# A change to a kernel

A Trainium2 kernel in raw Bass for eight cores. Each change is traced through the code before it is run; then its result is given, and at the end why.

## The inputs

From the reference program:

~~~python
D_MODEL = 1024
BATCH = 1
SEQ = 512
DEPTH = 1
RWKV_HEAD_DIM = 64
RWKV_WIDTH = D_MODEL // 2
RWKV_HEADS = RWKV_WIDTH // RWKV_HEAD_DIM
RWKV_DECAY_LORA = 64
RWKV_AAA_LORA = 64
RWKV_GATE_LORA = 128
RWKV_LN_EPS = 64e-5
HGRN_HEAD_DIM = 128
HGRN_WIDTH = D_MODEL // 2
HGRN_HEADS = HGRN_WIDTH // HGRN_HEAD_DIM
HGRN_VALUE_DIM = HGRN_WIDTH // HGRN_HEADS
HGRN_CHUNK = 64
F_FLOOR = 1e-30
MLA_HEADS = 8
MLA_Q_RANK = D_MODEL // 4
MLA_KV_RANK = D_MODEL // 8
MLA_NOPE_DIM = 64
MLA_ROPE_DIM = 32
MLA_V_DIM = 64
MLA_WIDTH = MLA_HEADS * MLA_V_DIM
MLA_SCALE = (MLA_NOPE_DIM + MLA_ROPE_DIM) ** -0.5
Q_BLOCK = 128
ROPE_THETA = 10000.0
NEG_BIG = -1e30
N_BRANCHES = 3
D_FF = 2816
CONV_WIDTH = 3
NORM_EPS = 1e-6
RW_SIZES = (RWKV_WIDTH, RWKV_WIDTH, RWKV_WIDTH, RWKV_DECAY_LORA, RWKV_AAA_LORA, RWKV_GATE_LORA)
HG_SIZES = (HGRN_WIDTH, HGRN_WIDTH, HGRN_WIDTH, HGRN_WIDTH)
MLA_SIZES = (MLA_Q_RANK, MLA_KV_RANK, MLA_ROPE_DIM)
RW_COLS = sum(RW_SIZES)
~~~

The reference program's inputs, by name, type and shape, before any split over the cores:

~~~text
x: float32 [1, 512, 1024]
c: float32 [1, 1024]
positions: int32 [1, 512]
ada_w: float32 [1, 1024, 6144]
ada_b: float32 [1, 6144]
w_in: float32 [1, 1024, 7328]
rwkv_mu: float32 [1, 1792]
rwkv_w0: float32 [1, 512]
rwkv_w2: float32 [1, 64, 512]
rwkv_a0: float32 [1, 512]
rwkv_a2: float32 [1, 64, 512]
rwkv_g2: float32 [1, 128, 512]
rwkv_k_k: float32 [1, 512]
rwkv_k_a: float32 [1, 512]
rwkv_r_k: float32 [1, 8, 64]
rwkv_ln_w: float32 [1, 512]
rwkv_ln_b: float32 [1, 512]
hgrn_lb: float32 [1, 512]
hgrn_norm_w: float32 [1, 128]
mla_q_norm_w: float32 [1, 256]
mla_w_uq: float32 [1, 256, 768]
mla_kv_norm_w: float32 [1, 128]
mla_w_ukv: float32 [1, 128, 1024]
branch_proj_a: float32 [1, 512, 1024]
branch_proj_b: float32 [1, 512, 1024]
branch_proj_c: float32 [1, 512, 1024]
w_out: float32 [1, 1024, 1024]
ffn_w_up: float32 [1, 1024, 5632]
ffn_conv_w: float32 [1, 3, 5632]
ffn_conv_b: float32 [1, 5632]
ffn_w_down: float32 [1, 2816, 1024]
final_norm_w: float32 [1024]
~~~

## The kernel

This version passes the check below. Parts that the changes do not touch are left out, as marked.

~~~python
from contextlib import ExitStack
import numpy as np
import concourse.bass as bass
from concourse import mybir
F32 = mybir.dt.float32
F32R = mybir.dt.float32r
I32 = mybir.dt.int32
ALU = mybir.AluOpType
ACT = mybir.ActivationFunctionType
AX = mybir.AxisListType
CORES = 8
P = 128
T = 512
D = 1024
KD = D // P
FF = 2816
NF = FF // P
W = P
W0 = T - W
OWN = T // CORES
# ... lines 21 to 26 stand in the diff
CHUNKS = T // CH
HG = 4
ML = 8
NOPE, ROPE = 64, 32
QK = NOPE + ROPE
MLA_SCALE = QK ** -0.5
NORM_EPS, RWKV_EPS = 1e-6, 64e-5
RW_COL, HG_COL, ML_COL, GATE_COL = 0, 1792, 3840, 4256
# ... lines 35 to 40 left out
def make_constants():
# ... lines 42 to 47 left out
    for n in (2, 4, 8, 16, 32):
        first = [x for x in range(CH) if (x // n) % 2 == 0]
        levels.append(np.array([[float((tt % CH // (2 * n) == x // (2 * n)) and (tt // n) % 2 == 1) for x in first]
                                for tt in range(P)], np.float32))
    c["level"] = np.concatenate(levels, 1)
# ... lines 53 to 61 stand in the diff
    hg = []
    for n in (1, 2, 4, 8, 16, 32, 64):
        second = [x for x in range(P) if (x // n) % 2 == 1]
        hg.append(np.array([[int((ss // (2 * n) == x // (2 * n)) and (ss // n) % 2 == 0) for x in second]
                            for ss in range(P)], np.int32))
    c = {k: c[k] for k in ("ident", "ones", *c)}
# ... lines 68 to 73 left out
def plan(a):
    groups, tiles = [], []
    kt = lambda w: w.rearrange("(k p) n -> p k n", p=P)
    ada, win, wo = kt(a["ada_w"][0]), kt(a["w_in"][0]), kt(a["w_out"][0])
    up, down = kt(a["ffn_w_up"][0]), kt(a["ffn_w_down"][0])
    proj = [kt(a[f"branch_proj_{b}"][0]) for b in "abc"]
# ... lines 80 to 91 left out
    for c0, names in ((1536, (12, 13)), (512, (4, 5)), (768, (6, 7)), (0, (0, 1)), (256, (2, 3)), (1024, (8, 9)),
                      (1280, (10, 11))):
        g = group("in", [(win[:, :, c0:c0 + 256], 0, 256)], KD, 256)
        tiles += [("rw_window" if x == 13 or x < 4 else "rw", x, g, (P * m, P * m + P)) for m, x in enumerate(names)]
    def gate(i):
        tiles.append(("gate", i, halves_of_k(win, GATE_COL + 512 * i, 512), (0, 512)))
# ... lines 98 to 100 left out
        tiles.append(("ada", g, g, (0, 256)))
# ... lines 102 to 105 left out
            tiles.append(("mod", g, g, (0, 256)))
# ... lines 107 to 124 left out
    tiles.append(("cq", 0, g, (0, P)))
    one_mod()
    tiles.append(("cq", 1, g, (P, 2 * P)))
    c0 = ML_COL + 256
    g = group("in", [(win[:, :, c0:c0 + 160], 0, 160), (win[:, :, c0 + 144:c0 + 160], 160, 16),
                        (win[:, :, c0 + 128:c0 + 144], 176, 16)], KD, 192)
    tiles.extend([("ckv", 0, g, (0, P)), ("kr", 0, g, (P, 192))])
# ... lines 132 to 134 left out
        for half in range(2):
            g = group("raw", [(proj[b][:, :, 512 * half:512 * (half + 1)], 0, 512)], 4, 512)
            tiles.append(("proj", 2 * b + half, g, (0, 512)))
    for half in range(2):
# ... lines 139 to 143 left out
        tiles.append(("up", t, g - 1, (0, 512)))
# ... lines 145 to 147 left out
def trunk(nc, a, out):
    groups, tiles = plan(a)
    ctx = ExitStack()
    with ctx:
        def sb(name, shape, dt=F32, c=ctx):
            return c.enter_context(nc.sbuf_tensor(name, shape, dt))
        sems = {}
        def sem(name):
            if name not in sems:
                sems[name] = ctx.enter_context(nc.semaphore(name))
            return sems[name]
# ... lines 159 to 166 left out
        late = sb("late", [P, 24, T])
        const = sb("const", [P, CONST_F.shape[1]])
        consti = sb("consti", [P, 7, CH], I32)
        vec = sb("vec", [P, V_ROWS])
        convv = sb("convv", [P, 2, 88])
        mod = sb("mod", [P, 48])
        condw = sb("condw", [P, KD, 32])
        small = sb("small", [P, 96])
# ... lines 175 to 182 stand in the diff
        ps = [banks[:, b, :] for b in range(8)]
        def cst(name):
            lo, hi = CONST_AT[name]
            return const[:, lo:hi]
        ident = cst("ident")
        ones = cst("ones")
        heads = cst("heads")
        def col(row, n=1):
            return vec[:, row:row + n]
        def flat(v):
# ... lines 193 to 199 stand in the diff
        LAST = small[:, 32:40]
        HALO_VALID = small[:, 64:65]
        xtok = flat(arena[:, 0:8, :]).rearrange("p (a d) -> p a d", a=4)
# ... lines 203 to 211 left out
        K, V, DEC, AA, KK = (arena[:, 4 * i:4 * i + 4, :] for i in range(5))
        R, YV = four(20), four(21)
# ... lines 214 to 217 left out
        LORA, LW = arena[:, 28, :], arena[:, 29, :]
        TM = arena[:, 28, :].rearrange("p (h q t) -> p h q t", h=2, q=PAIRS)
# ... lines 220 to 228 left out
        QT, GL = ar_space[:, 1280:1408], ar_space[:, 1408:1536]
# ... lines 230 to 234 left out
        HZ, HV, HQ, HOG = K, AA, four(16), four(22)
# ... lines 236 to 241 left out
        HVT = arena[:, 30:34, :].rearrange("p h (c t) -> p h c t", c=4)
        HKT = flat(arena[:, 34:37, :]).rearrange("p (h c t) -> p h c t", h=HG, c=3)
# ... lines 244 to 246 left out
        SUF = flat(arena[:, 41:44, :]).rearrange("p (h t) -> p h t", h=HG)
# ... lines 248 to 255 left out
        SIN, COS, ANG, RED = (PAD[:, i, :] for i in range(4))
        KHD, VM = late[:, 0:8, :], late[:, 8:12, :]
# ... lines 258 to 272 stand in the diff
        units = [i for i, t in enumerate(tiles) if t[0] in ("rw", "f", "i", "ckv", "kr")]
        unit_of = {i: u for u, i in enumerate(units)}
        ada_no = {g: n for n, g in enumerate([g for g, x in enumerate(groups) if x[0] == "ada"])}
        G_TAIL = next(t[2] for t in tiles if t[0] == "out")
        G_UP = next(t[2] for t in tiles if t[0] == "up")
# ... lines 278 to 286 left out
        for i, (kind, arg, g, cols) in enumerate(tiles):
# ... lines 288 to 312 left out
        for i, (kind, arg, g, cols) in enumerate(tiles):
            last_tile[g] = i if kind != "mod" else last_tile[g]
# ... lines 315 to 323 left out
        def by_k(g):
            nk, n = groups[g][2], groups[g][3]
            return slot[g][:, 0:nk * n].rearrange("p (k n) -> p k n", k=nk)
        def split_part(buf, u, i):
            m0, m1 = tiles[i][3]
            return buf[:, u % 2, 0:KD * (m1 - m0)].rearrange("p (k n) -> p k n", k=KD)
# ... lines 330 to 342 stand in the diff
        unit_pair = {units[u]: units[u - 1] for u in range(1, len(units)) if tiles[units[u]][2] == tiles[units[u - 1]][2]}
        first_step = {}
        for n, (i, k, _) in enumerate(FILL):
            first_step.setdefault(i, first_step.get(unit_pair.get(i), n))
# ... lines 347 to 351 left out
        def _(sp):
            rows = [("ada_b", V_ADA, 48), ("rwkv_mu", V_MU, 14), ("rwkv_w0", V_W0, 4), ("rwkv_a0", V_A0, 4),
# ... lines 354 to 356 left out
            def load(g):
                kind, parts, nk, n = groups[g]
                if reuse.get(g):
                    sp.wait_ge(sem(reuse[g][0]), reuse[g][1])
                for src, off, w in parts:
                    sp.dma_start(by_k(g)[:, :, off:off + w], src).then_inc(sem(landed[g][0]), 16)
            early = MOD_ORDER
            for name, r0, n in rows:
                sp.dma_start(vrows[r0:r0 + n, :], a[name].rearrange("(r p) -> r p", p=P)).then_inc(sem("ld_vec"), 16)
            cw = a["ffn_conv_w"].rearrange("(r p) -> r p", p=P)
            sp.dma_start(crow[0:88, 0, :], cw[0:88, :]).then_inc(sem("ld_vec"), 16)
            sp.dma_start(crow[0:44, 1, :], cw[88:132, :]).then_inc(sem("ld_vec"), 16)
            sp.dma_start(crow[44:88, 1, :], a["ffn_conv_b"].rearrange("(r p) -> r p", p=P)).then_inc(sem("ld_vec"), 16)
            sp.dma_start(VROW, a["valid"].rearrange("(o t) -> o t", o=1)).then_inc(sem("ld_valid"), 16)
# ... lines 371 to 376 left out
            for g in early[2:] + list(range(len(MOD_ORDER), len(groups))):
                load(g)
                if g == g_of("rw", 4):
                    sp.wait_ge(sem("mod_row"), 1)
                    sp.dma_start(LW[0:64, :], a["rwkv_w2"][0]).then_inc(sem("ld_lora"), 16)
                    sp.dma_start(LW[64:128, :], a["rwkv_a2"][0]).then_inc(sem("ld_lora"), 16)
                    sp.dma_start(const[:, 2 * P:], a["const_f"][:, 2 * P:]).then_inc(sem("ld_const"), 16)
                if g == g_of("rw_window", 2):
# ... lines 385 to 392 stand in the diff
                if g == g_of("gate", 0) + 1:
                    sp.wait_ge(sem("hg_tail"), HG)
                    for k in range(2):
                        sp.dma_start(by_head(WUQ[:, k, :], NOPE), uq[:, k, :, 0:NOPE]).then_inc(sem("ld_mla"), 16)
                    sp.dma_start(by_head(WUK, NOPE), ukv[:, :, 0:NOPE]).then_inc(sem("ld_mla"), 16)
                    sp.dma_start(by_head(WUV, NOPE), ukv[:, :, NOPE:P]).then_inc(sem("ld_mla"), 16)
                    for k in range(2):
# ... lines 400 to 413 stand in the diff
                for i in (i for i in units if tiles[i][2] == g):
                    u = unit_of[i]
# ... lines 416 to 435 left out
        def _(pe):
            def tile_bank(i):
# ... lines 438 to 443 stand in the diff
                    strip = slice(32 * (k % 4), 32 * (k % 4) + 32)
                    q = pe.matmul(o[strip, 0:256], condw[:, k, :], by_k(g)[:, k, :], start=k < 4, stop=k >= 4)
                return q
            def products(i, k0, k1, o):
                kind, arg, g, (m0, m1) = tiles[i]
                depth = DEPTH.get(kind, KD)
                if i in unit_of:
                    u = unit_of[i]
                    hi, lo = split_part(whi, u, i), split_part(wlo, u, i)
                    if k0 == 0:
                        pe.wait_ge(sem(lowered(u)[0]), lowered(u)[1])
                    o = o[0:m1 - m0, :]
                    for k in range(k0, k1):
                        if i == 0:
                            pe.wait_ge(sem("h_split"), k + 1)
                        pe.matmul(o, hi[:, k, :], hhi[:, k, :], start=k == 0, stop=False)
                        pe.matmul(o, hi[:, k, :], hlo[:, k, :], start=False, stop=False)
                        q = pe.matmul(o, lo[:, k, :], hhi[:, k, :], start=False, stop=k == depth - 1)
                elif kind in ("rw_window", "q", "o", "cq"):
                    t0 = 0 if kind == "rw_window" else HALO
                    if k0 == 0:
                        pe.wait_ge(sem(landed[g][0]), landed[g][1])
                        pe.wait_ge(sem("h_window"), 1)
                    for k in range(k0, k1):
                        q = pe.matmul(o[:, 0:HALO + W - t0], by_k(g)[:, k, m0:m1], hwin[:, k, t0:], start=k == 0, stop=k == depth - 1)
                elif kind == "ada":
                    q = row_sums(g, o)
                elif kind == "mod":
                    pe.wait_ge(*freed(tile_at["ada", g]))
                    row = sums[:, ada_no[g] % 2, :]
                    if 12 <= ada_no[g] < 20:
# ... lines 475 to 491 stand in the diff
                    q.then_inc(sem("tile_ready"), 1)
            taken, point_no, bank = [0], [0], [None]
            def point():
                n = done_steps[point_no[0]]
                point_no[0] += 1
                for i, k0, k1 in FILL[taken[0]:n]:
                    if k0 == 0:
                        bank[0] = tile_bank(i)
                        if tiles[i][0] == "proj":
                            pe.wait_ge(sem(("rw_out", "hg_out", "oc_copied")[tiles[i][1] // 2]), (1, 1, ML)[tiles[i][1] // 2])
# ... lines 502 to 507 left out
            pe.transpose(ps[6][:, 256:344], crow[0:88, 1, :], ident[0:88, 0:88]).then_inc(sem("vec_in_psum"), 1)
            pe.wait_ge(sem("ld_valid"), 16)
            pe.matmul(ps[7], ones[0:1, :], VROW, start=True, stop=True).then_inc(sem("vec_in_psum"), 1)
# ... lines 511 to 569 left out
            for j in range(RW_TILES):
# ... lines 571 to 615 left out
                for l, n in enumerate((2, 4, 8, 16, 32)):
                    for p in range(PAIRS):
                        for h in range(2):
                            for c in range(2):
                                first = TM[half_of(c), h, p, :].rearrange("p (b w n) -> p b w n", w=2, n=n)[:, :, 0, :]
# ... lines 621 to 664 left out
                for p in range(PAIRS):
                    for part in range(3):
                        for h in range(2):
                            for c in range(2):
                                rows, hs, b = half_of(c), half_of(h), ps[4 + c]
# ... lines 670 to 705 left out
            def hgrn_turn(n):
# ... lines 707 to 715 left out
                src, chunks = (HV, 4) if n < HG else (SUF, 3)
# ... lines 717 to 798 left out
            pe.wait_ge(sem("rope_keys"), ML - 1)
# ... lines 800 to 817 left out
            for h in range(ML):
                turn_probs(h)
                if h + 2 < ML:
                    score(h + 2)
                point()
                if h:
# ... lines 824 to 857 stand in the diff
            for t in range(NF // 2):
                g = G_DOWN + t
                pe.wait_ge(sem(landed[g][0]), landed[g][1])
# ... lines 861 to 869 stand in the diff
            def link(ins):
                steps[0] += 1
                ins.then_inc(sem("act_chain"), 1)
                act.wait_ge(sem("act_chain"), steps[0])
            staged = [0]
            N_UNITS_RW = sum(i < N_RW for i in units) + 2
            def stage(upto):
                while staged[0] <= min(upto, len(units) - 1):
# ... lines 878 to 884 left out
                    act.activation(split_part(whi, u, i), by_k(g)[:, :, m0:m1], ACT.Copy).then_inc(sem("w_hi"), 1)
# ... lines 886 to 892 left out
            def read_out(i):
                kind, arg = tiles[i][0], tiles[i][1]
# ... lines 895 to 898 left out
                if kind == "ada":
                    act.activation(sums[:, ada_no[arg] % 2, :], b[:, 0:256], ACT.Copy).then_inc(sem(f"bank_free{i % 2}"), 1)
                    return
                if kind == "f" or kind == "i":
                    act.wait_ge(sem("rw_hats"), arg + 1)
                    q = act.activation((HZ if kind == "f" else HV)[:, arg, :], b, ACT.Copy)
                elif kind == "q" or kind == "o":
# ... lines 906 to 912 stand in the diff
                elif kind == "ckv":
                    act.wait_ge(sem("bonus_ready"), 1)
                    q = act.activation(CKV, b, ACT.Copy)
                else:
                    act.activation(KR[0:32, :], b[0:32, :], ACT.Copy)
# ... lines 918 to 939 left out
            act.activation(LAST, col(V_C, 8), ACT.Sigmoid).then_inc(sem("small_read"), 1)
            act.wait_ge(sem("small_set"), 1)
            act.activation(X_ROOT, X_SQ, ACT.Sqrt, bias=EPS, scale=1.0 / D).then_inc(sem("small_read"), 1)
            act.wait_ge(sem("vec_in_psum"), 2)
            act.activation(VALID, ps[7], ACT.Copy).then_inc(sem("small_read"), 1)
# ... lines 945 to 990 left out
            for j in range(RW_TILES):
# ... lines 992 to 995 left out
                def turned(l):
# ... lines 997 to 1040 left out
            def hgrn_token_major(n):
                act.wait_ge(sem("hg_tok_turned"), n + 1)
                h, src = n % HG, ps[3 + 2 * (n % 2)]
                dst, src = (HVT[:, h, :, :], src) if n < HG else (HKT[:, h, :, :], src[:, 0:3 * P])
# ... lines 1045 to 1055 left out
                    act.wait_ge(*freed(tile_at["cq", 0]))
                    act.wait_ge(*freed(tile_at["cq", 1]))
# ... lines 1058 to 1066 left out
                    act.wait_ge(*freed(tile_at["ckv", 0]))
# ... lines 1068 to 1084 left out
            act.activation(HSCR.rearrange("p a t -> p (a t)"), ps[5], ACT.Sqrt, bias=EPS, scale=1.0 / P).then_inc(sem("hg_rooted"), 1)
# ... lines 1086 to 1090 left out
            for t in range(4):
                act.wait_ge(sem("vm_done"), t + 1)
                act.activation(VM[:, t, :], ps[7 - t % 2], ACT.Copy).then_inc(sem("vm_copied"), 1)
            act.wait_ge(sem("rope_key"), 1)
            for h in range(POOL_KEYS, ML):
                act.activation(KHD[NOPE:QK, h, :], KHD[NOPE:QK, 0, :], ACT.Copy).then_inc(sem("rope_keys"), 1)
            point()
            point()
            def prob(h):
# ... lines 1100 to 1102 left out
                act.activation(PRB[:, h % 2, :], ps[2 + h % 2], ACT.Exp, bias=small[:, 48 + h % 2:49 + h % 2],
                               scale=MLA_SCALE, accum_out=small[:, 50 + h % 2:51 + h % 2]).then_inc(sem("prob"), 1)
# ... lines 1105 to 1107 left out
            for h in range(ML):
# ... lines 1109 to 1111 left out
                act.activation(PT[:, h % 2, :], ps[4 + h % 2], ACT.Copy).then_inc(sem("pt_copied"), 1)
                point()
# ... lines 1114 to 1136 stand in the diff
                    act.wait_ge(sem("glu_ready"), t - 1)
                act.activation(SIG[t % 2], TAP[3 * (t % 2)][:, 2:4, :], ACT.Sigmoid).then_inc(sem("gate_sig"), 1)
            for t in range(UP_TILES):
                i = tile_at["up", t]
# ... lines 1141 to 1147 stand in the diff
            gate_sigmoid(UP_TILES - 1)
# ... lines 1149 to 1160 stand in the diff
            def link(ins):
                steps[0] += 1
                ins.then_inc(sem("dve_chain"), 1)
                dve.wait_ge(sem("dve_chain"), steps[0])
            mul, add, sub = ALU.mult, ALU.add, ALU.subtract
            read_to, point_no = [N_RW], [0]
            def read_out(i):
                kind, arg, g, _ = tiles[i]
                b = ps[i % 2]
                if kind == "mod":
                    n = ada_no[g]
                    dve.wait_ge(sem("tile_ready"), i + 1)
# ... lines 1173 to 1189 stand in the diff
                        if branch == 1:
                            link(q)
                        else:
                            q.then_inc(sem("rows_in"), 1)
# ... lines 1194 to 1199 left out
            dve.memset(small[:, 1:2], RWKV_EPS).then_inc(sem("small_set"), 1)
# ... lines 1201 to 1268 left out
            def key_norm(j, k):
# ... lines 1270 to 1273 left out
                elif k < 5:
                    part = nrm[:, P * (k - 1):P * k]
# ... lines 1276 to 1297 left out
            for i in range(N_RW):
                kind, x = tiles[i][0], tiles[i][1]
                bk = ps[i % 2]
                dst = LORA if x == 12 else GL if x == 13 else R[:, x, :] if x < 4 else (K, V)[x // 4 - 1][:, x % 4, :]
# ... lines 1302 to 1329 left out
            last = LAST.unsqueeze(2).broadcast_to([P, CHUNKS, CH])
# ... lines 1331 to 1337 left out
            def rotary_angles(k):
                magic, c1, c2 = 12582912.0, 6.28125, 0.0019350051879882812
# ... lines 1340 to 1345 left out
                else:
                    dst, quarter = ((SIN, 0.0), (COS, 0.25))[(k - 2) // 8]
# ... lines 1348 to 1366 left out
            for j in range(RW_TILES):
# ... lines 1368 to 1386 left out
                for l, n in enumerate((2, 4, 8, 16, 32)):
# ... lines 1388 to 1401 left out
                    first = TM.rearrange("p h (g e) (b w n) -> p e (h g) b w n", e=2, w=2, n=n)[:, :, :, :, 0, :]
# ... lines 1403 to 1526 left out
            dve.wait_ge(*freed(tile_at["kr", 0]))
# ... lines 1528 to 1544 left out
            for i in range(4):
                rows = slice(32 * i, 32 * i + 32)
# ... lines 1547 to 1563 left out
            def copy_head(h):
                dve.wait_ge(sem("oc_done"), h + 1)
                rows = slice(64 * (h % 2), 64 * (h % 2) + 64)
                dve.tensor_copy(outs[rows, 8 + h // 2, :], ps[6 + h % 2][rows, 0:W]).then_inc(sem("oc_copied"), 1)
# ... lines 1568 to 1570 left out
            for h in range(ML):
# ... lines 1572 to 1576 left out
                if h + 2 < ML:
                    row_max(h + 2)
                point()
                if h:
# ... lines 1581 to 1608 stand in the diff
                u = ps[2 + t % 2][:, 0:4 * ROWS].rearrange("p (s f t) -> p s f t", s=2, f=2)
                taps = [TAP[3 * (t % 2) + i] for i in range(3)]
                wide = [v.rearrange("p (s f) t -> p s f t", s=2) for v in taps]
                dve.wait_ge(sem("u_turned"), t + 1)
# ... lines 1613 to 1622 left out
                link(dve.tensor_tensor(SIG[2], taps[0][:, 0:2, :], taps[0][:, 2:4, :], mul))
                dve.wait_ge(sem("gate_sig"), t + 1)
# ... lines 1625 to 1641 stand in the diff
        "mla_kv_norm_w", "mla_w_ukv", "branch_proj_a", "branch_proj_b", "branch_proj_c", "w_out", "ffn_w_up",
        "ffn_conv_w", "ffn_conv_b", "ffn_w_down", "final_norm_w"]
_FLAT = {"c", "ada_b", "rwkv_mu", "rwkv_w0", "rwkv_a0", "rwkv_k_k", "rwkv_k_a", "rwkv_r_k", "rwkv_ln_w", "rwkv_ln_b",
         "hgrn_lb", "hgrn_norm_w", "mla_q_norm_w", "mla_kv_norm_w", "ffn_conv_w", "ffn_conv_b", "final_norm_w"}
def core_masks(core):
    first = T - OWN * (core + 1)
# ... lines 1648 to 1651 left out
def kernel(**inputs):
# ... lines 1653 to 1661 left out
    for core in range(CORES):
        n = OWN * (core + 1)
        own = dict(shared)
# ... lines 1665 to 1674 left out
~~~

## The check

Each version is built for the chip and then run in the instruction-level simulator with its race detector on. The run must end, and the outputs must be finite and agree with the reference within bounds. A version can fail by a data race, a semaphore race, a deadlock, NaN or inf, wrong values, a read of memory that it has not written, or a refusal by the build. The simulator fills memory that was never written with NaN and refuses most reads of bytes that still belong to an earlier tile. The race detector takes semaphore waits and drains, with what follows from them, as order. Queue order serves between TensorE's matmuls and transposes, except in the row-tile case below; on another engine it does not order a compute instruction's write after an earlier compute instruction's read, whatever the distance. It also counts as data races, when nothing orders them, two engines on one PSUM bank and 32-partition quadrant, reads included; two matmuls from different row tiles of one tiling mode into one bank and quadrant; and two Pool instructions in which different Q7 cores both read or both write the same 16 partitions, the cores being counted from each operand's start partition. A wait on an engine's compute instruction covers its earlier compute instructions. Most reads of SBUF or PSUM bytes last written under another tensor's name are refused, padding included.

## Change 1, to the kernel above

~~~diff
--- before.py
+++ after.py
@@ -21,6 +21,10 @@
 HALO = 2
 ROWS = OWN + HALO
 R0 = T - ROWS
+STRIP = 32
+OWN_COLS, HALO_COLS = 256, 128
+COLS = OWN_COLS + HALO_COLS
+KEPT = OWN + STRIP
 RW_TILES = 4
 CH = 64
 PAIRS = T // P
@@ -53,9 +57,8 @@
     c["ones"] = np.ones((P, P), np.float32)
     c["heads"] = ((s // CH) == (t // CH)).astype(np.float32)
     c["eye64"] = (s % CH == np.arange(CH)[None, :]).astype(np.float32)
-    j = np.arange(ROWS)[None, :]
-    c["halo_last"] = (s == (j + HALO) % ROWS).astype(np.float32)
-    c["halo_first"] = (s == (j - HALO) % ROWS).astype(np.float32)
+    c["fold_own"] = (s % OWN == t % OWN).astype(np.float32)
+    c["fold_halo"] = (s % STRIP == t % STRIP).astype(np.float32)
     inv = (10000.0 ** (-np.arange(0, ROPE, 2, dtype=np.float32) / ROPE)).astype(np.float32)
     c["freq"] = np.tile(inv, P // 16)[:, None].astype(np.float32)
     c["rsign"] = np.where(np.arange(P) % ROPE < ROPE // 2, -1.0, 1.0)[:, None].astype(np.float32)
@@ -175,8 +178,8 @@
         hwin = sb("hwin", [P, KD, HALO + W])
         outs = sb("outs", [P, 12, W])
         GATES = sb("gates", [P, 6, T])
-        G1 = sb("gate1", [P, D])
-        G2 = sb("gate2", [P, D])
+        G1 = sb("gate1", [P, 2, COLS])
+        G2 = sb("gate2", [P, 2, COLS])
         PAD = sb("padded", [P, 4, T])
         arena = sb("arena", [P, 47, T])
         banks = ctx.enter_context(nc.psum_tensor("bank", [P, 8, T], F32))
@@ -193,7 +196,6 @@
             return v.rearrange("p a t -> p (a t)")
         def four(u):
             return arena[:, u, :].rearrange("p (a t) -> p a t", a=4)
-        hrows = hwin[:, :, HALO + R0 - W0:]
         EPS, REPS = small[:, 0:1], small[:, 1:2]
         LBV, OMLB = small[:, 4:8], small[:, 8:12]
         ONE_MU = small[:, 16:30]
@@ -258,15 +260,17 @@
         QH = flat(late[:, 12:14, :]).rearrange("p (h t) -> p h t", h=ML)
         PRB, PT = late[:, 14:16, :], late[:, 16:18, :]
         SMASK = late[:, 18, :]
-        Y = flat(GATES[:, 0:2, :])
-        X2, X1, XN = (flat(late[:, 2 * i:2 * i + 2, :]) for i in range(3))
-        YT, H2T = (flat(late[:, 2 * i:2 * i + 2, :])[:, 0:KD * ROWS].rearrange("p (k t) -> p k t", k=KD) for i in (3, 4))
-        U = late[:, 10:12, :]
+        Y = GATES[:, 0:2, 0:COLS]
+        X2, X1, XN = (late[:, 2 * i:2 * i + 2, 0:COLS] for i in range(3))
+        YT, H2T = (flat(late[:, 2 * i:2 * i + 2, :])[:, 0:KD * KEPT].rearrange("p (k t) -> p k t", k=KD) for i in (3, 4))
+        U = late[:, 10:12, 0:COLS]
         TAP = [late[:, 12 + i // 2, 256 * (i % 2):256 * (i % 2) + 256].rearrange("p (c t) -> p c t", c=4) for i in range(6)]
         SIG = [late[:, 15, 128 * i:128 * i + 128].rearrange("p (c t) -> p c t", c=2) for i in range(4)]
         GLU = flat(late[:, 16:19, :])[:, 0:NF * OWN].rearrange("p (f t) -> p f t", f=NF)
-        FIN, XR = flat(late[:, 19:21, :]), flat(late[:, 21:23, :])
+        FIN, XR = late[:, 19:21, 0:OWN_COLS], late[:, 21:23, 0:COLS]
         SQ = late[:, 23, :]
+        SQ1, ROOT1, RSTD1 = small[:, 66:70], small[:, 70:72], small[:, 72:74]
+        SQ2, ROOT2, RSTD2 = small[:, 44:46], small[:, 46:47], small[:, 47:48]
         POOL_KEYS = 5
         MOD_ORDER = [0, 4, 1, 5, 2, 6, 3, 7]
         SHIFT_ORDER = [2 * g + m for g in MOD_ORDER if g < 4 for m in range(2)]
@@ -330,13 +334,13 @@
         def freed(i):
             return sem(f"bank_free{i % 2}"), i // 2 + 1
         tile_at = {(t[0], t[1]): i for i, t in enumerate(tiles)}
-        STEP = {"f": 1, "i": 1, "ckv": 1, "kr": 1, "gate": 1, "proj": 1, "q": 4, "o": 4, "cq": 4, "ada": 8, "mod": 1}
+        STEP = {"f": 1, "i": 1, "ckv": 1, "kr": 1, "gate": 2, "proj": 1, "q": 4, "o": 4, "cq": 4, "ada": 8, "mod": 1}
         DEPTH = {"proj": 4, "mod": 1}
         FILL = [(i, k, k + STEP[t[0]]) for i, t in enumerate(tiles) if t[0] in STEP
                 for k in range(0, DEPTH.get(t[0], KD), STEP[t[0]])]
         N_RW = 2 * 7
-        POINTS = ([3, 2] + [2, 2] * 5 + [2, 2, 2] + [1] * 5) * RW_TILES
-        POINTS += [14, 2, 4, 3, 3, 3, 3, 2, 2] + [0, 0, 4, 3] + [2] + [1] * (ML - 1) + [8]
+        POINTS = ([3, 2] + [2, 2] * 2 + [2, 1] * 3 + [2, 2, 1] + [1] * 5) * RW_TILES
+        POINTS += [14, 2, 4, 2, 2, 1, 1, 1, 1] + [0, 0, 4, 3] + [2] + [1] * (ML - 1) + [8]
         done_steps = np.cumsum(POINTS).tolist()
         assert sum(POINTS) >= len(FILL), (sum(POINTS), len(FILL))
         LEAD = 5
@@ -385,8 +389,15 @@
                     sp.dma_start(ANG.bitcast(I32), a["positions"].partition_broadcast(P)).then_inc(sem("ld_pos"), 16)
                     sp.dma_start(consti[:].rearrange("p a b -> p (a b)"), a["const_i"]).then_inc(sem("ld_masks"), 16)
                     b = a["ada_b"].rearrange("(j d) -> j d", d=D)
-                    sp.dma_start(G1[:], b[2].partition_broadcast(P)).then_inc(sem("ld_gate_bias"), 16)
-                    sp.dma_start(G2[:], b[5].partition_broadcast(P)).then_inc(sem("ld_gate_bias"), 16)
+                    for gate, v in ((G1, b[2]), (G2, b[5])):
+                        by_half = v.rearrange("(p h c) -> h p c", p=2, h=2)
+                        by_strip = v.rearrange("(p s c) -> s p c", p=2, s=4)
+                        for h in range(2):
+                            sp.dma_start(gate[OWN * h:OWN * (h + 1), :, 0:OWN_COLS], by_half[h].partition_broadcast(OWN)
+                                         ).then_inc(sem("ld_gate_bias"), 16)
+                        for x in range(4):
+                            sp.dma_start(gate[STRIP * x:STRIP * (x + 1), :, OWN_COLS:COLS], by_strip[x].partition_broadcast(STRIP)
+                                         ).then_inc(sem("ld_gate_bias"), 16)
                 if g == g_of("cq", 0):
                     sp.wait_ge(sem("rw_hats"), RW_TILES)
                     sp.dma_start(GW, a["rwkv_g2"][0]).then_inc(sem("ld_lora"), 16)
@@ -400,14 +411,20 @@
                         sp.dma_start(by_head(WROPE[:, k, :], ROPE), uq[:, k, :, NOPE:QK]).then_inc(sem("ld_mla"), 16)
                     sp.wait_ge(sem("tile_ready"), tile_at["kr", 0] + 1)
                     sp.dma_start(SMASK, a["score_mask"]).then_inc(sem("ld_smask"), 16)
-                    sp.dma_start(XR[0:OWN, :], a["x"][T - OWN:T, :]).then_inc(sem("ld_rows"), 16)
-                    sp.dma_start(XR[OWN:ROWS, :], a["x"][R0:T - OWN, :]).then_inc(sem("ld_rows"), 16)
-                    sp.dma_start(FIN[0:OWN, :], a["final_norm_w"].partition_broadcast(OWN)).then_inc(sem("ld_rows"), 16)
+                    own = a["x"][T - OWN:T, :].rearrange("t (p h c) -> h t p c", p=2, h=2)
+                    halo = a["x"][R0:R0 + STRIP, :].rearrange("t (p s c) -> s t p c", p=2, s=4)
+                    fin = a["final_norm_w"].rearrange("(p h c) -> h p c", p=2, h=2)
+                    for h in range(2):
+                        sp.dma_start(XR[OWN * h:OWN * (h + 1), :, 0:OWN_COLS], own[h]).then_inc(sem("ld_rows"), 16)
+                        sp.dma_start(FIN[OWN * h:OWN * (h + 1), :, :], fin[h].partition_broadcast(OWN)).then_inc(sem("ld_rows"), 16)
+                    for x in range(4):
+                        sp.dma_start(XR[STRIP * x:STRIP * (x + 1), :, OWN_COLS:COLS], halo[x]).then_inc(sem("ld_rows"), 16)
+            result = out.rearrange("t (p h c) -> p h t c", p=2, h=2)
             for half in range(2):
                 sp.wait_ge(sem("result"), half + 1)
-                sp.dma_start(out[:, 512 * half:512 * half + 512], XN[0:OWN, 512 * half:512 * half + 512]
-                             ).then_inc(sem("stored"), 16)
-            sp.wait_ge(sem("stored"), 32)
+                for h in range(2):
+                    sp.dma_start(result[half, h], XN[OWN * h:OWN * (h + 1), half, 0:OWN_COLS]).then_inc(sem("stored"), 16)
+            sp.wait_ge(sem("stored"), 64)
         @block.gpsimd
         def _(pool):
             for g in range(G_UP):
@@ -438,6 +455,13 @@
                 if i >= 2:
                     pe.wait_ge(*freed(i - 2))
                 return ps[i % 2]
+            def own_rows(o, lhs, w, first, last):
+                for h in range(2):
+                    for m in range(2):
+                        r0 = OWN * h + STRIP * m
+                        q = pe.matmul(o[r0:r0 + STRIP, :], lhs[:, STRIP * m:STRIP * (m + 1)],
+                                      w[:, OWN_COLS * h:OWN_COLS * (h + 1)], start=first, stop=last)
+                return q
             def row_sums(g, o):
                 pe.wait_ge(sem(landed[g][0]), landed[g][1])
                 for k in range(KD):
@@ -475,17 +499,30 @@
                         for m in range(2):
                             q = pe.matmul(o[:, m:m + 1], row[:, P * m:P * (m + 1)], ones[:, 0:1], start=True, stop=True)
                     else:
-                        q = pe.matmul(o[:, 0:256], ones, row, start=True, stop=True)
+                        half = ada_no[g] % 2
+                        pe.matmul(o[OWN * half:OWN * (half + 1), 0:OWN_COLS], ones[:, 0:OWN], row, start=True, stop=True)
+                        for m in range(2):
+                            x = 2 * half + m
+                            q = pe.matmul(o[STRIP * x:STRIP * (x + 1), OWN_COLS:COLS], ones[:, 0:STRIP],
+                                          row[:, P * m:P * (m + 1)], start=True, stop=True)
                 else:
-                    rows = {"gate": hrows, "out": YT, "up": H2T}.get(kind)
                     for k in range(k0, k1):
                         if k % 4 == 0:
                             pe.wait_ge(sem(landed[g + k // 4][0]), landed[g + k // 4][1])
                         if kind == "proj":
-                            lhs = outs[:, 4 * (arg // 2) + k, R0 - W0:W]
+                            v = outs[:, 4 * (arg // 2) + k, :]
+                            own, halo = v[:, W - OWN:W], v[:, R0 - W0:R0 - W0 + STRIP]
+                        elif kind == "gate":
+                            v = hwin[:, k, :]
+                            own, halo = v[:, HALO + W - OWN:HALO + W], v[:, HALO + R0 - W0:HALO + R0 - W0 + STRIP]
                         else:
-                            lhs = rows[:, k, :]
-                        q = pe.matmul(o[0:ROWS, :], lhs, by_k(g + k // 4)[:, k % 4, :], start=k == 0, stop=k == depth - 1)
+                            v = (YT if kind == "out" else H2T)[:, k, :]
+                            own, halo = v[:, 0:OWN], v[:, OWN:KEPT]
+                        w = by_k(g + k // 4)[:, k % 4, :]
+                        own_rows(o[:, 0:OWN_COLS], own, w, k == 0, False)
+                        for x in range(4):
+                            q = pe.matmul(o[STRIP * x:STRIP * (x + 1), OWN_COLS:COLS], halo, w[:, P * x:P * (x + 1)],
+                                          start=False, stop=k == depth - 1)
                         if k == 3 and depth == KD:
                             q.then_inc(sem("first_half"), 1)
                 if kind == "ada" or k1 == depth:
@@ -824,34 +861,47 @@
                     head_out(h - 1)
             head_out(ML - 1)
             point()
-            def turn_rows(src, how, bank0):
-                for d in range(KD):
-                    if d % 4 == 0:
-                        pe.wait_ge(sem("rows_in"), turned[0] // 4 + 1)
-                    q = pe.matmul(ps[bank0 + d // 4][:, ROWS * (d % 4):ROWS * (d % 4 + 1)], src[0:ROWS, P * d:P * (d + 1)],
-                                  how[0:ROWS, :], start=True, stop=True)
-                    turned[0] += 1
-                    if d % 4 == 3:
-                        q.then_inc(sem("rows_turned"), 1)
-            turned = [0]
-            turn_rows(Y, cst("halo_last"), 2)
-            pe.wait_ge(sem("rows_out"), 2)
+            def turn_block(dst, src, width):
+                own = dst.rearrange("p (h c t) -> p c h t", h=2, c=2)
+                for c in range(2):
+                    pe.matmul(own[:, c, :, width - OWN:width] if width == ROWS else own[:, c, :, 0:OWN], src[:, P * c:P * (c + 1)],
+                              ident.rearrange("p (h t) -> p h t", h=2), start=True, stop=True)
+                n = width - OWN
+                by_strip = dst.rearrange("p (s t) -> p s t", s=4)
+                halo = by_strip[:, :, 0:n] if width == ROWS else by_strip[:, :, OWN:width]
+                return pe.matmul(halo, src[:, OWN_COLS:COLS], ident.rearrange("p (s t) -> p s t", s=4)[:, :, 0:n],
+                                 start=True, stop=True)
+            for p in range(2):
+                pe.wait_ge(sem("rows_in"), p + 1)
+                turn_block(ps[2 + p][:, 0:4 * KEPT], Y[:, p, :], KEPT).then_inc(sem("rows_turned"), 1)
             for half in range(2):
                 i = tile_at["out", half]
-                products(i, 0, KD, tile_bank(i))
-            turn_rows(XN, cst("halo_first"), 4)
+                o = tile_bank(i)
+                for k in (0, 4):
+                    if half == 0:
+                        pe.wait_ge(sem("rows_out"), k // 4 + 1)
+                    products(i, k, k + 4, o)
+            for half in range(2):
+                pe.wait_ge(sem("row_squares"), 2 * half + 2)
+                for m, name in enumerate(("fold_own", "fold_halo")):
+                    q = pe.matmul(ps[6][:, m:m + 1], cst(name), SQ1[:, 2 * half + m:2 * half + m + 1],
+                                  start=half + m == 0, stop=half + m == 2)
+            q.then_inc(sem("row_summed"), 1)
+            for p in range(2):
+                pe.wait_ge(sem("rows_in"), 3 + p)
+                turn_block(ps[4 + p][:, 0:4 * KEPT], XN[:, p, :], KEPT).then_inc(sem("rows_turned"), 1)
             def turn_up(t):
                 pe.wait_ge(sem("u_copied"), t + 1)
                 if t >= 2:
                     pe.wait_ge(sem("conv_read"), t - 1)
-                for c in range(4):
-                    q = pe.transpose(ps[2 + t % 2][:, ROWS * c:ROWS * (c + 1)], U[0:ROWS, t % 2, P * c:P * (c + 1)],
-                                     ident[0:ROWS, 0:ROWS])
-                q.then_inc(sem("u_turned"), 1)
-            pe.wait_ge(sem("h2_ready"), KD + 1)
+                turn_block(ps[2 + t % 2][:, 0:4 * ROWS], U[:, t % 2, :], ROWS).then_inc(sem("u_turned"), 1)
             for t in range(UP_TILES):
                 i = tile_at["up", t]
-                products(i, 0, KD, tile_bank(i))
+                o = tile_bank(i)
+                for k in (0, 4):
+                    if t == 0:
+                        pe.wait_ge(sem("h2_ready" if k else "h2_value"), 1)
+                    products(i, k, k + 4, o)
                 if t:
                     turn_up(t - 1)
             turn_up(UP_TILES - 1)
@@ -861,9 +911,13 @@
                 pe.wait_ge(sem("glu_ready"), t + 1)
                 for k in range(2):
                     for half in range(2):
-                        q = pe.matmul(ps[6 + half][0:OWN, :], GLU[:, 2 * t + k, :], by_k(g)[:, k, 512 * half:512 * half + 512],
-                                      start=t + k == 0, stop=t == NF // 2 - 1 and k == 1)
+                        q = own_rows(ps[6][:, OWN_COLS * half:OWN_COLS * (half + 1)], GLU[:, 2 * t + k, :],
+                                     by_k(g)[:, k, 512 * half:512 * half + 512], t + k + half == 0, t == NF // 2 - 1 and k + half == 2)
                 q.then_inc(sem("down_part"), 1)
+            for half in range(2):
+                pe.wait_ge(sem("row_squares"), 5 + half)
+                q = pe.matmul(ps[2][:, 0:1], cst("fold_own"), SQ2[:, half:half + 1], start=half == 0, stop=half == 1)
+            q.then_inc(sem("row_summed"), 1)
         @block.scalar
         def _(act):
             steps = [0]
@@ -906,7 +960,7 @@
                     act.wait_ge(sem("rw_hats"), arg + 1)
                     q = act.activation((HQ if kind == "q" else HOG)[:, arg, :], b[:, 0:W], ACT.Copy)
                 elif kind == "gate":
-                    q = act.activation(GATES[0:ROWS, arg, :], b[0:ROWS, :], ACT.Sigmoid)
+                    q = act.activation(GATES[:, arg, 0:COLS], b[:, 0:COLS], ACT.Sigmoid)
                     act.wait_ge(sem("rw_hats"), RW_TILES if arg < 4 else 1)
                 elif kind == "cq":
                     q = act.activation(CQ[:, arg, :], b[:, 0:W], ACT.Copy)
@@ -1114,23 +1168,27 @@
                 if h + 2 < ML:
                     prob(h + 2)
             point()
-            for n in range(2):
-                act.wait_ge(sem("rows_turned"), n + 1)
-                act.activation(YT[:, 4 * n:4 * n + 4, :], ps[2 + n][:, 0:4 * ROWS].rearrange("p (k t) -> p k t", k=4), ACT.Copy
+            for p in range(2):
+                act.wait_ge(sem("rows_turned"), p + 1)
+                act.activation(YT[:, 4 * p:4 * p + 4, :], ps[2 + p][:, 0:4 * KEPT].rearrange("p (k t) -> p k t", k=4), ACT.Copy
                                ).then_inc(sem("rows_out"), 1)
             act.activation(small[:, 92:93], EPS, ACT.Sqrt)
             for half in range(2):
                 act.wait_ge(sem("x_half"), half + 1)
-                act.activation(SQ[0:ROWS, :], X1[0:ROWS, 512 * half:512 * half + 512], ACT.Square,
-                               accum_out=small[0:ROWS, 66 + half:67 + half]).then_inc(sem("row_squares"), 1)
-                act.wait_ge(sem("row_squares"), half + 1)
+                if half:
+                    act.wait_ge(sem("row_squares"), 2)
+                for m, (c0, c1) in enumerate(((0, OWN_COLS), (OWN_COLS, COLS))):
+                    act.activation(SQ[:, c0:c1], X1[:, half, c0:c1], ACT.Square, accum_out=SQ1[:, 2 * half + m:2 * half + m + 1]
+                                   ).then_inc(sem("row_squares"), 1)
             act.wait_ge(sem("row_summed"), 1)
-            act.activation(small[0:ROWS, 69:70], small[0:ROWS, 68:69], ACT.Sqrt, bias=EPS[0:ROWS, :], scale=1.0 / D
-                           ).then_inc(sem("row_rooted"), 1)
-            for d in range(0, KD // 2):
-                act.wait_ge(sem("rows_turned"), 3 + d // 4)
-                act.activation(H2T[:, d, :], ps[4 + d // 4][:, ROWS * (d % 4):ROWS * (d % 4 + 1)], ACT.Identity,
-                               scale=mod[:, 32 + d:33 + d], bias=mod[:, 24 + d:25 + d]).then_inc(sem("h2_value"), 1)
+            act.activation(ROOT1, ps[6][:, 0:2], ACT.Sqrt, bias=EPS, scale=1.0 / D).then_inc(sem("row_rooted"), 1)
+            act.wait_ge(sem("rows_turned"), 3)
+            for d in range(KD // 2):
+                q = act.activation(H2T[:, d, :], ps[4][:, KEPT * d:KEPT * (d + 1)], ACT.Identity,
+                                   scale=mod[:, 32 + d:33 + d], bias=mod[:, 24 + d:25 + d])
+            link(q)
+            halo = H2T[:, 0:KD // 2, OWN:OWN + HALO]
+            act.activation(halo, halo, ACT.Copy, scale=HALO_VALID).then_inc(sem("h2_value"), 1)
             def gate_sigmoid(t):
                 act.wait_ge(sem("conv_done"), t + 1)
                 if t >= 2:
@@ -1141,7 +1199,7 @@
                 act.wait_ge(sem("tile_ready"), i + 1)
                 if t >= 2:
                     act.wait_ge(sem("u_turned"), t - 1)
-                act.activation(U[0:ROWS, t % 2, :], ps[i % 2][0:ROWS, :], ACT.Copy).then_inc(sem("u_copied"), 1)
+                act.activation(U[:, t % 2, :], ps[i % 2][:, 0:COLS], ACT.Copy).then_inc(sem("u_copied"), 1)
                 act.sem_inc(sem(f"bank_free{i % 2}"), 1)
                 if t:
                     gate_sigmoid(t - 1)
@@ -1149,12 +1207,10 @@
             act.activation(small[:, 93:94], EPS, ACT.Sqrt)
             for half in range(2):
                 act.wait_ge(sem("x_half"), half + 3)
-                act.activation(SQ[0:OWN, :], X2[0:OWN, 512 * half:512 * half + 512], ACT.Square,
-                               accum_out=small[0:OWN, 72 + half:73 + half]).then_inc(sem("row_squares"), 1)
-                act.wait_ge(sem("row_squares"), half + 3)
+                act.activation(SQ[:, OWN_COLS * half:OWN_COLS * (half + 1)], X2[:, half, 0:OWN_COLS], ACT.Square,
+                               accum_out=SQ2[:, half:half + 1]).then_inc(sem("row_squares"), 1)
             act.wait_ge(sem("row_summed"), 2)
-            act.activation(small[0:OWN, 75:76], small[0:OWN, 74:75], ACT.Sqrt, bias=EPS[0:OWN, :], scale=1.0 / D
-                           ).then_inc(sem("row_rooted"), 1)
+            act.activation(ROOT2, ps[2][:, 0:1], ACT.Sqrt, bias=EPS, scale=1.0 / D).then_inc(sem("row_rooted"), 1)
         @block.vector
         def _(dve):
             steps = [0]
@@ -1173,17 +1229,18 @@
                     if 12 <= n < 20:
                         q = dve.tensor_tensor(mod[:, 2 * n:2 * n + 2], b[:, 0:2], vec[:, 2 * n:2 * n + 2], add)
                     else:
-                        dve.wait_ge(sem("ld_gate_bias"), 32)
-                        dst = (G1 if n < 12 else G2)[:, 256 * (n % 4):256 * (n % 4) + 256]
-                        q = dve.tensor_tensor(dst, b[:, 0:256], dst, add)
+                        dve.wait_ge(sem("ld_gate_bias"), 192)
+                        part = slice(OWN * (n % 2), OWN * (n % 2) + OWN)
+                        dst = (G1 if n < 12 else G2)[part, n % 4 // 2, :]
+                        q = dve.tensor_tensor(dst, b[part, 0:COLS], dst, add)
                     q.then_inc(sem(f"bank_free{i % 2}"), 1)
                 elif kind == "proj":
                     branch, half = arg // 2, arg % 2
-                    gate, y = GATES[0:ROWS, arg, :], GATES[0:ROWS, half, :]
+                    gate, y = GATES[:, arg, 0:COLS], GATES[:, half, 0:COLS]
                     dve.wait_ge(sem("tile_ready"), i + 1)
                     dve.wait_ge(*freed(tile_at["gate", 0]))
                     dve.wait_ge(*freed(tile_at["gate", 1]))
-                    link(dve.tensor_tensor(gate, gate, b[0:ROWS, :], mul))
+                    link(dve.tensor_tensor(gate, gate, b[:, 0:COLS], mul))
                     dve.sem_inc(sem(f"bank_free{i % 2}"), 1)
                     if branch:
                         q = dve.tensor_tensor(y, y, gate, add)
@@ -1581,28 +1638,29 @@
                     copy_head(h - 1)
             copy_head(ML - 1)
             point()
-            dve.wait_ge(sem("ld_rows"), 48)
+            dve.wait_ge(sem("ld_rows"), 128)
             for half in range(2):
                 i = tile_at["out", half]
-                n = slice(512 * half, 512 * half + 512)
                 dve.wait_ge(sem("tile_ready"), i + 1)
-                link(dve.tensor_tensor(X1[0:ROWS, n], ps[i % 2][0:ROWS, :], G1[0:ROWS, n], mul))
+                link(dve.tensor_tensor(X1[:, half, :], ps[i % 2][:, 0:COLS], G1[:, half, :], mul))
                 dve.sem_inc(sem(f"bank_free{i % 2}"), 1)
-                dve.tensor_tensor(X1[0:ROWS, n], X1[0:ROWS, n], XR[0:ROWS, n], add).then_inc(sem("x_half"), 1)
+                dve.tensor_tensor(X1[:, half, :], X1[:, half, :], XR[:, half, :], add).then_inc(sem("x_half"), 1)
             link(dve.tensor_scalar(mod[:, 32:40], mod[:, 32:40], 1.0, None, add))
-            dve.wait_ge(sem("row_squares"), 2)
-            dve.tensor_tensor(small[0:ROWS, 68:69], small[0:ROWS, 66:67], small[0:ROWS, 67:68], add).then_inc(sem("row_summed"), 1)
+            dve.wait_ge(sem("x_half"), 2)
             dve.wait_ge(sem("row_rooted"), 1)
-            link(dve.reciprocal(small[0:ROWS, 70:71], small[0:ROWS, 69:70]))
+            link(dve.reciprocal(RSTD1, ROOT1))
             for half in range(2):
-                n = slice(512 * half, 512 * half + 512)
-                dve.tensor_scalar(XN[0:ROWS, n], X1[0:ROWS, n], small[0:ROWS, 70:71], None, mul).then_inc(sem("rows_in"), 1)
+                dve.tensor_scalar(XN[:, half, 0:OWN_COLS], X1[:, half, 0:OWN_COLS], RSTD1[:, 0:1], None, mul)
+                dve.tensor_scalar(XN[:, half, OWN_COLS:COLS], X1[:, half, OWN_COLS:COLS], RSTD1[:, 1:2], None, mul
+                                  ).then_inc(sem("rows_in"), 1)
+            dve.wait_ge(sem("rows_turned"), 4)
             for d in range(KD // 2, KD):
-                dve.wait_ge(sem("rows_turned"), 3 + d // 4)
-                dve.tensor_scalar(H2T[:, d, :], ps[4 + d // 4][:, ROWS * (d % 4):ROWS * (d % 4 + 1)], mod[:, 32 + d:33 + d],
-                                  mod[:, 24 + d:25 + d], mul, add).then_inc(sem("h2_value"), 1)
-            dve.wait_ge(sem("h2_value"), KD)
-            dve.tensor_scalar(H2T[:, :, 0:HALO], H2T[:, :, 0:HALO], HALO_VALID, None, mul).then_inc(sem("h2_ready"), KD + 1)
+                k = d - KD // 2
+                q = dve.tensor_scalar(H2T[:, d, :], ps[5][:, KEPT * k:KEPT * (k + 1)], mod[:, 32 + d:33 + d],
+                                      mod[:, 24 + d:25 + d], mul, add)
+            link(q)
+            halo = H2T[:, KD // 2:KD, OWN:OWN + HALO]
+            dve.tensor_scalar(halo, halo, HALO_VALID, None, mul).then_inc(sem("h2_ready"), 1)
             def conv_vector(v, t):
                 return v.rearrange("p (s f) -> p s f", s=2)[:, :, 2 * t:2 * t + 2].unsqueeze(3).broadcast_to([P, 2, 2, OWN])
             for t in range(UP_TILES):
@@ -1625,17 +1683,14 @@
                 dve.tensor_tensor(GLU[:, 2 * t:2 * t + 2, :], SIG[2], SIG[t % 2], mul).then_inc(sem("glu_ready"), 1)
             dve.wait_ge(sem("down_part"), NF // 2)
             for half in range(2):
-                n = slice(512 * half, 512 * half + 512)
-                link(dve.tensor_tensor(X2[0:OWN, n], ps[6 + half][0:OWN, :], G2[0:OWN, n], mul))
-                dve.tensor_tensor(X2[0:OWN, n], X2[0:OWN, n], X1[0:OWN, n], add).then_inc(sem("x_half"), 1)
-            dve.wait_ge(sem("row_squares"), 4)
-            dve.tensor_tensor(small[0:OWN, 74:75], small[0:OWN, 72:73], small[0:OWN, 73:74], add).then_inc(sem("row_summed"), 1)
+                x2 = X2[:, half, 0:OWN_COLS]
+                link(dve.tensor_tensor(x2, ps[6][:, OWN_COLS * half:OWN_COLS * (half + 1)], G2[:, half, 0:OWN_COLS], mul))
+                dve.tensor_tensor(x2, x2, X1[:, half, 0:OWN_COLS], add).then_inc(sem("x_half"), 1)
+            dve.wait_ge(sem("x_half"), 4)
             dve.wait_ge(sem("row_rooted"), 2)
-            link(dve.reciprocal(small[0:OWN, 76:77], small[0:OWN, 75:76]))
-            dve.wait_ge(sem("ld_rows"), 48)
+            link(dve.reciprocal(RSTD2, ROOT2))
             for half in range(2):
-                n = slice(512 * half, 512 * half + 512)
-                dve.scalar_tensor_tensor(XN[0:OWN, n], X2[0:OWN, n], small[0:OWN, 76:77], FIN[0:OWN, n], mul, mul
+                dve.scalar_tensor_tensor(XN[:, half, 0:OWN_COLS], X2[:, half, 0:OWN_COLS], RSTD2, FIN[:, half, :], mul, mul
                                          ).then_inc(sem("result"), 1)
 _INS = ["c", "ada_w", "ada_b", "w_in", "rwkv_mu", "rwkv_w0", "rwkv_w2", "rwkv_a0", "rwkv_a2", "rwkv_g2",
         "rwkv_k_k", "rwkv_k_a", "rwkv_r_k", "rwkv_ln_w", "rwkv_ln_b", "hgrn_lb", "hgrn_norm_w", "mla_q_norm_w", "mla_w_uq",
~~~

### Trace

1. The diff in order.
- Constants: `STRIP`=32, `OWN_COLS`=256, `HALO_COLS`=128, `COLS`=384, `KEPT`=96. `fold_own` and `fold_halo` [128,128] replace two [128,66] tables.
- Buffers: `G1`/`G2` become [P,2,384]. `hrows` goes. `Y`, `X2`, `X1`, `XN`, `YT`, `H2T`, `U`, `FIN`, `XR` get new shapes. `SQ1`..`RSTD2` take `small` 66:74 and 44:48.
- Fill: `STEP["gate"]` 1 to 2, and `POINTS` changes.
- SP: 12 gate bias loads, 8 row loads, 4 stores.
- PE: `own_rows`, the mod row, the products, `turn_block` on banks 2 to 5, fold sums in banks 6 and 2, down sums all in bank 6.
- ACT: gate, YT, squares, roots, H2T 0..3 with its halo, U.
- DVE: gate bias, proj, X1, XN, H2T 4..7, X2, result.

2. Space. The constants grow by 2*128-2*66 = 124 floats, 496 bytes per partition. The gates shrink by 2*256*4 = 2048 bytes. `H2T` takes 8*96 = 768 of 1024 floats. Closed.

3. Does the new layout agree with itself? Column = 512p+256h+c for own rows, on partitions 64h+t. Halo column = 512p+128s+c, on partitions 32s+t. Loads: `by_half[h]` is [2,256] broadcast over 64 and `by_strip[x]` is [2,128] broadcast over 32; both match their destinations. Each gate has 2+4 loads, so 12*16 = 192, the wait. Rows: 2 own, 2 FIN, 4 halo = 8*16 = 128, the wait. The x halo is rows 446..477, inside 512. Stores: 4*16 = 64, the wait.

4. The mod row. For n=9: half=1, p=0. PE writes `o[64:128, 0:256]`, then strips x=2 and 3 at columns 256:384 from row columns 0:128 and 128:256. Those are global 256:384 and 384:512, the columns of strips 2 and 3. DVE reads `b[64:128, 0:384]`, all written. The later `start=True` clears bits and not data, as the Trainium skill's PSUM page states, so the own part survives. n=8..11 and 20..23 cover both halves of both p, so every part of G1 and G2 gets its addend.

5. Products, k=0: `own_rows` sends r0 = 0, 32, 64, 96, each `start=True`, into four quadrants, columns 0:256. Then four halo matmuls with `start=False` write columns 256:384. Could they add to stale sums? The first matmul in each quadrant cleared the bits of the whole bank there (the same page), so the first halo write overwrites. At k=7 the halo matmuls carry stop in each quadrant; the own ones never do. The page says stop has no effect on the chip, and every quadrant of the bank gets a stop last. All use K=128, so no row tiles differ. Lhs columns: gate own 66:130 and halo 64:96 of 130; proj own 64:128 and halo 62:94 of 128. Both start at token 446 for the halo. Legal and in bounds.

6. `turn_block`. Own for c: out[j,h,t] = src[64h+t, 128c+j], placed in block 2h+c, which is column 256h+128c+j. Halo: out[j,s,t] = src[32s+t, 256+j], block s. With width 96, own is at 0:64 and halo at 64:96, as `OWN:KEPT` reads. With width 66, halo is at 0:2 and own at 2:66, the order the convolution's `u` view keeps. Does a zero of the identity meet an unwritten NaN? Y comes from `GATES[:, arg, 0:COLS]` on 128 partitions, U from `b[:, 0:COLS]`, and X1 is full. All are finite, halo rows 2..31 being real tokens.

7. YT and out. ACT raises `rows_out` to 1 and 2; PE waits 1 before k=0 and 2 before k=4. Both halves of out use YT after that. The first later use of banks 2 and 3 (`turn_up`) stands behind `rows_out` 2. Closed.

8. Squares. ACT increments `row_squares` twice per half: 1,2,3,4. PE waits 2, then 4. Bank 6 column 0 starts at half 0; column 1 is first written with `start=False` over cleared bits, so it overwrites, and half 1 adds. Stop comes with column 1 of half 1, the last matmul there. Folds: own adds two partitions, halo four; with two p that is 1024 values each. `SQ` reuse is held by the wait for 2. The earlier DVE reader of bank 6, `copy_head`, is behind `oc_copied` at ML, awaited for proj.

9. `row_summed` 1 lets ACT read bank 6 into ROOT1; DVE waits `row_rooted`, inverts under `link`, and writes XN in two instructions per half, only the second incrementing. A wait on it covers the first. `rows_in` goes 3, 4 and PE waits `3 + p`. Down sums in bank 6 come after `glu_ready`, so after that ACT read.

10. H2T. ACT reads bank 4 after `rows_turned` 3; DVE reads bank 5 after 4. The banks differ, so no collision. `mod[:, 32:40]` plus 1 is linked on DVE before XN, and ACT reaches it through `rows_in` and `rows_turned`. The halo masks at 64:66 follow `link(q)` on each engine. ACT's mask has a [P,1] SBUF scale, which the Trainium skill's ScalarE page allows as a per-partition pointer. The writer of `HALO_VALID` is left out. PE waits `h2_value` 1 for k=0..3 and `h2_ready` 1 for k=4..7: one increment each, the right halves.

11. Up and down. U is rewritten at t>=2 after `u_turned` t-1. Down: t=k=half=0 starts all four quadrants; half 1 first overwrites cleared columns; the last at t=10, k=1, half=1 stops. DVE reads after `down_part` 11. Then x_half 3, 4; `row_squares` 5, 6; PE writes bank 2 column 0. DVE's last read of bank 2 (t=10) precedes x_half 3 on DVE, and PE's wait on 5 follows it. ROOT2, RSTD2 and the result follow. FIN was covered by the wait for 128.

12. Fill. Six gate tiles go from 8 to 4 steps: 24 fewer. Old POINTS: 36*4 + 36+7+17 = 204. New: 32*4 + 28+7+17 = 180, also 24 fewer, so the assert keeps its margin. Points per window tile stay 20 and the tail nine stay nine. Does a tile now arrive later than a wait such as ACT's on `freed(tile_at["cq", 0])`? The gates' places in the order are left out, so this cannot be closed. The shape, four steps fewer per RW tile and eight in the tail, fits four gates in the first phase and two after.

13. `small` 44:48: earlier users, if any, are left out. The new writes come after `x_half` 3 and follow all attention work. Partitions from 66 up of `GATES` and late 19:23 are new writes; another user covering whole tiles would already have met rows 0:64.

14. Weighing: no printed line gives a fault. The riskiest new access is the halo accumulation with `start=False`, closed by `own_rows(..., k == 0, False)` touching all four quadrants first. What remains is the fill schedule against hidden waits. A pass is forecast, with deadlock as the next possibility.

Verdict before the run: it passes the check (chance of passing: 77 in 100).

### Result

The version passed the check. It also gave the right result on a Trainium2 chip.

## Why change 1 passed

A near version failed with a data race:

~~~text
PsumBankConflict: PSUM bank conflict (core 0): Activation READ(bank) and the earlier DVE READ(bank) both use PSUM bank 4, partitions 0-31, and nothing orders them: the earlier instruction is DVE instruction #532 and engine Activation is only synchronized with DVE instructions through #528.
[cut]
~~~

From that version to this one (the hunks that bear on the fault; one other is left out):

~~~diff
--- before.py
+++ after.py
@@ -1183,10 +1183,11 @@
             act.wait_ge(sem("row_summed"), 1)
             act.activation(ROOT1, ps[6][:, 0:2], ACT.Sqrt, bias=EPS, scale=1.0 / D).then_inc(sem("row_rooted"), 1)
-            for p in range(2):
-                act.wait_ge(sem("rows_turned"), 3 + p)
-                for k in (0, 1):
-                    d = 4 * p + k
-                    act.activation(H2T[:, d, :], ps[4 + p][:, KEPT * k:KEPT * (k + 1)], ACT.Identity,
-                                   scale=mod[:, 32 + d:33 + d], bias=mod[:, 24 + d:25 + d]).then_inc(sem("h2_value"), 1)
+            act.wait_ge(sem("rows_turned"), 3)
+            for d in range(KD // 2):
+                q = act.activation(H2T[:, d, :], ps[4][:, KEPT * d:KEPT * (d + 1)], ACT.Identity,
+                                   scale=mod[:, 32 + d:33 + d], bias=mod[:, 24 + d:25 + d])
+            link(q)
+            halo = H2T[:, 0:KD // 2, OWN:OWN + HALO]
+            act.activation(halo, halo, ACT.Copy, scale=HALO_VALID).then_inc(sem("h2_value"), 1)
             def gate_sigmoid(t):
                 act.wait_ge(sem("conv_done"), t + 1)
@@ -1653,14 +1654,12 @@
                 dve.tensor_scalar(XN[:, half, OWN_COLS:COLS], X1[:, half, OWN_COLS:COLS], RSTD1[:, 1:2], None, mul
                                   ).then_inc(sem("rows_in"), 1)
-            for p in range(2):
-                dve.wait_ge(sem("rows_turned"), 3 + p)
-                for k in (2, 3):
-                    d = 4 * p + k
-                    q = dve.tensor_scalar(H2T[:, d, :], ps[4 + p][:, KEPT * k:KEPT * (k + 1)], mod[:, 32 + d:33 + d],
-                                          mod[:, 24 + d:25 + d], mul, add)
-                link(q)
-                dve.wait_ge(sem("h2_value"), 2 * p + 2)
-                halo = H2T[:, 4 * p:4 * p + 4, OWN:OWN + HALO]
-                dve.tensor_scalar(halo, halo, HALO_VALID, None, mul).then_inc(sem("h2_ready"), 1)
+            dve.wait_ge(sem("rows_turned"), 4)
+            for d in range(KD // 2, KD):
+                k = d - KD // 2
+                q = dve.tensor_scalar(H2T[:, d, :], ps[5][:, KEPT * k:KEPT * (k + 1)], mod[:, 32 + d:33 + d],
+                                      mod[:, 24 + d:25 + d], mul, add)
+            link(q)
+            halo = H2T[:, KD // 2:KD, OWN:OWN + HALO]
+            dve.tensor_scalar(halo, halo, HALO_VALID, None, mul).then_inc(sem("h2_ready"), 1)
             def conv_vector(v, t):
                 return v.rearrange("p (s f) -> p s f", s=2)[:, :, 2 * t:2 * t + 2].unsqueeze(3).broadcast_to([P, 2, 2, OWN])
~~~

The easiest place to break was the reading of the turned rows in PSUM banks 4 and 5 into `H2T`. Two engines share that work right after PE raises `rows_turned`, and nothing orders ACT and DVE against each other there.

Here ACT waits for `rows_turned` 3 and reads only `ps[4][:, KEPT * d:KEPT * (d + 1)]`. DVE waits for 4 and reads only `ps[5][:, KEPT * k:KEPT * (k + 1)]`. PE may fill bank 5 while ACT reads bank 4, and those banks also differ. Each engine then masks its own halo behind its own `link(q)`. PE takes `h2_value` 1 before `k=0` and `h2_ready` 1 before `k=4`.

The near version split each bank by column block: ACT read blocks 0 and 1 of `ps[4 + p]`, DVE blocks 2 and 3, both released by the same `rows_turned` count. The message names an Activation read and DVE #532, both reads of bank 4. #532 is likely one of the `p=0`, `k` in `(2, 3)` reads. ACT was synchronized only through #528, likely an `XN` write reached through `rows_in`.

The deciding rule, from the checker's rules, the message and the Trainium skill's PSUM page: two engines on one bank and quadrant need order, even for reads of disjoint columns.

The trace in hindsight. The forecast was right. Step 10 decided it: "The banks differ, so no collision" is the fact that the near version lacked. The recounts hold: 12*16 = 192, 8*16 = 128 and 4*16 = 64 for the loads and stores, 204 and 180 for `POINTS`, 1024 values in each fold sum.

Step 14 ranked the `start=False` halo sums as the riskiest access, while the near run points to the bank split. Steps 10, 12 and 13 rested partly on left-out lines: the writer of `HALO_VALID`, the places of the gates in the fill order, and other users of `small` 44:48. Step 12's split of four gates and two was a guess. The result settles that these caused no failure, without confirming that split.

To carry over. When a change divides the evacuation of PSUM between ACT and DVE, check that engines with no wait between them read different banks or quadrants; disjoint columns of one bank do not suffice, even for two reads.
